# A change to a kernel

A Trainium2 kernel in Tile. Each change is traced through the code before it is run; then its result is given, and at the end why.

## The inputs

From the reference program:

~~~python
D_MODEL = 2048
BATCH = 1
SEQ = 512
DEPTH = 1
CTX_LEN = 256
GRID_W = 64
HEAD_DIM = 128
DA_HEADS = 8
DA_HALF = HEAD_DIM // 2
MLA_HEADS = 8
MLA_NOPE = 128
MLA_ROPE = 64
MLA_V = 128
Q_RANK = 384
KV_RANK = 256
ROPE_DIM = 64
ROPE_BASE = 10000.0
D_FF = 5632
CONV_W = 3
N_MOD = 6
EPS = 1e-6
Q_BLOCK = 128
DA_WIDTH = DA_HEADS * HEAD_DIM
MLA_WIDTH = MLA_HEADS * MLA_V
MIX_WIDTH = DA_WIDTH + MLA_WIDTH
MLA_QK = MLA_NOPE + MLA_ROPE
IN_WIDTH = 3 * DA_WIDTH + Q_RANK + KV_RANK + MLA_ROPE
DA_SCALE = 1.0 / math.sqrt(DA_HALF)
MLA_SCALE = 1.0 / math.sqrt(MLA_QK)
kernel_name = "hybrid_diffattn_mla_convffn_dit_layer"
_drawn_inputs = setup_inputs
def setup_inputs(seed: int = 0) -> dict:
    key = jax.random.key(seed)
    ks = jax.random.split(key, 24)
    f32 = jnp.float32
    def nrm(k, shape, fan_in, gain=1.0):
        return (gain * fan_in ** -0.5) * jax.random.normal(k, shape, f32)
    def gain(k, shape):
        return 1.0 + 0.05 * jax.random.normal(k, shape, f32)
    L = DEPTH
    return {
        "x": jax.random.normal(ks[0], (BATCH, SEQ, D_MODEL), f32),
        "c": jax.random.normal(ks[1], (BATCH, D_MODEL), f32),
        "ctx": jax.random.normal(ks[2], (BATCH, CTX_LEN, D_MODEL), f32),
        "c_ctx": jax.random.normal(ks[3], (D_MODEL,), f32),
        "w_ada": nrm(ks[4], (L, D_MODEL, N_MOD * D_MODEL), D_MODEL, 0.5),
        "b_ada": 0.02 * jax.random.normal(ks[5], (L, N_MOD * D_MODEL), f32),
        "norm1_w": gain(ks[6], (L, D_MODEL)),
        "w_in": nrm(ks[7], (L, D_MODEL, IN_WIDTH), D_MODEL),
        "q_norm_w": gain(ks[8], (L, Q_RANK)),
        "kv_norm_w": gain(ks[9], (L, KV_RANK)),
        "w_uq": nrm(ks[10], (L, Q_RANK, MLA_HEADS * MLA_QK), Q_RANK),
        "w_ukv": nrm(ks[11], (L, KV_RANK, MLA_HEADS * (MLA_NOPE + MLA_V)), KV_RANK),
        "lambda_q1": 0.1 * jax.random.normal(ks[12], (L, DA_HALF), f32),
        "lambda_k1": 0.1 * jax.random.normal(ks[13], (L, DA_HALF), f32),
        "lambda_q2": 0.1 * jax.random.normal(ks[14], (L, DA_HALF), f32),
        "lambda_k2": 0.1 * jax.random.normal(ks[15], (L, DA_HALF), f32),
        "subln_w": gain(ks[16], (L, HEAD_DIM)),
        "w_o": nrm(ks[17], (L, MIX_WIDTH, D_MODEL), MIX_WIDTH),
        "norm2_w": gain(ks[18], (L, D_MODEL)),
        "w_up": nrm(ks[19], (L, D_MODEL, 2 * D_FF), D_MODEL),
        "conv_w": nrm(ks[20], (L, CONV_W, D_FF), CONV_W),
        "conv_b": 0.02 * jax.random.normal(ks[21], (L, D_FF), f32),
        "w_down": nrm(ks[22], (L, D_FF, D_MODEL), D_FF),
        "final_w": gain(ks[23], (D_MODEL,)),
    }
def setup_inputs(seed=0):
    import zlib
    import numpy as np
    out = dict(_drawn_inputs(seed))
    spreads = {}
    factors = {'norm1_w': 8.0,
     'q_norm_w': 8.0,
     'kv_norm_w': 8.0,
     'w_uq': 3.329,
     'lambda_q1': 7.862,
     'lambda_k1': 3.184,
     'lambda_q2': 64.0,
     'lambda_k2': 7.039,
     'subln_w': 6.104,
     'norm2_w': 3.615,
     'conv_b': 8.0}
    for name, (base, spread) in spreads.items():
        noise = np.random.default_rng([zlib.crc32(name.encode()), seed]).standard_normal(out[name].shape)
        drawn = base * np.exp(spread * noise) if base else spread * noise
        out[name] = __import__('jax').numpy.asarray(drawn.astype(out[name].dtype))
    for name, factor in factors.items():
        out[name] = (out[name] * factor).astype(out[name].dtype)
    return out
~~~

## The kernel

This version passes the check below. Parts that the changes do not touch are left out, as marked.

~~~python
import math
from contextlib import ExitStack
import concourse.bass as bass
import concourse.tile as tile
from concourse import mybir
from concourse.masks import make_identity
from concourse._compat import with_exitstack
F32 = mybir.dt.float32
F32R = mybir.dt.float32r
BF16 = mybir.dt.bfloat16
AF = mybir.ActivationFunctionType
ALU = mybir.AluOpType
AX = mybir.AxisListType
PSUM = bass.MemoryType.PSUM
P = 128
D = 2048
KT = D // P
T = 512
C = 256
TT = T + C
GRID_W = 64
# ... lines 22 to 29 left out
NKEY = TT // P
NQT = T // P
FC = 4
# ... lines 33 to 44 left out
def layer_kernel(ctx: ExitStack, tc: tile.TileContext, small, rope, c_row, cc_row, x_t, ctx_t, ada, ada_k,
                 w_g0, w_f, w_v, w_uqn, w_uqr, w_ukv, w_o, w_up0, w_up, w_dn, out_t):
    nc = tc.nc
    pe, ve, sc, gp = nc.tensor, nc.vector, nc.scalar, nc.gpsimd
    cst = ctx.enter_context(tc.tile_pool(name="cst", bufs=1))
    dram = ctx.enter_context(tc.tile_pool(name="dram", bufs=1, space=bass.MemoryType.DRAM))
# ... lines 51 to 53 left out
    def nm(s):
        n[0] += 1
        return f"{s}{n[0]}"
# ... lines 57 to 61 left out
    def split(dst_h, dst_l, src, scale=None):
        if scale is None:
            sc.copy(dst_h, src)
            ve.tensor_tensor(dst_l, src, dst_h.bitcast(F32), op=ALU.subtract)
        else:
            sc.mul(dst_h, src, scale)
            ve.scalar_tensor_tensor(out=dst_l, in0=src, scalar=scale, in1=dst_h.bitcast(F32),
                                    op0=ALU.mult, op1=ALU.subtract)
    def wraw(src, cols=1024):
        raw = wrp.tile([P, 1024], F32, tag="wr", name=nm("wr"))
        nc.sync.dma_start(raw[:, :cols], src)
        return raw
    def wblock(src, cols=1024):
        raw = wraw(src, cols)
        hi = wp.tile([P, 1024], F32R, tag="wh", name=nm("wh"), bufs=3)
        lo = wp.tile([P, 1024], F32R, tag="wl", name=nm("wl"), bufs=3)
        split(hi[:, :cols], lo[:, :cols], raw[:, :cols])
        return hi, lo
    def split_tiles(pool, tags, shape, bufs, src, scale=None):
        hl = [pool.tile(shape, F32R, tag=g, name=nm(g), bufs=bufs) for g in tags]
        split(hl[0], hl[1], src, scale)
        return hl
    def mm3(out, st, mv, start, stop, skip=False):
        kw = {"skip_group_check": True} if skip else {}
# ... lines 86 to 89 left out
    sm.tile([P, 64], F32, name="edge")
# ... lines 91 to 101 left out
    ones32 = cst.tile([P, P], F32, name="ones32")
    ve.memset(ones32, 1.0)
    epst = cst.tile([P, 1], F32, name="epst")
    ve.memset(epst, EPS)
    modx = cst.tile([P, 96], F32, name="modx")
    modc = cst.tile([P, 16], F32, name="modc")
    a1 = cst.tile([P, 2 * KT], F32, name="a1")
    b1 = cst.tile([P, KT], F32, name="b1")
    a2 = cst.tile([P, KT], F32, name="a2")
    neglam = cst.tile([P, 1], F32, name="neglam")
    subs = cst.tile([P, 1], F32, name="subs")
    silu_c = dram.tile([1, D], F32, name="silu_c")
    q0_d = dram.tile([2, P, T], F32, name="q0_d")
    cq_d = [dram.tile([2, P, T], F32, name=f"cq_d{i}") for i in range(3)]
    ckv_d = [dram.tile([2, P, TT], F32, name=f"ckv_d{i}") for i in range(2)]
    x1_d = [dram.tile([P, T], F32, name=f"x1_d{i}") for i in range(KT)]
# ... lines 118 to 124 stand in the diff
        ve.stream_shuffle(t2, ps, mask=[i ^ 16 for i in range(32)])
        ve.tensor_tensor(t2, t2, ropet[:, 1, :], op=ALU.mult)
        ve.tensor_tensor(out, out, t2, op=ALU.add)
    def exp_ln_tables():
        tc.keep_in_program_order(sc.preload_act_table_set("natural_log_exp_and_others"))
    def rstd(out, ssq, dim, t1, t2):
        sc.activation(out, ssq, AF.Ln, bias=epst, scale=1.0 / dim)
        sc.activation(out, out, AF.Exp, scale=-0.5)
        ve.tensor_scalar(out=t1, in0=ssq, scalar1=1.0 / dim, scalar2=EPS, op0=ALU.mult, op1=ALU.add)
        ve.scalar_tensor_tensor(out=t2, in0=out, scalar=-0.5, in1=out, op0=ALU.mult, op1=ALU.mult)
        ve.tensor_tensor(t2, t2, t1, op=ALU.mult)
        ve.scalar_tensor_tensor(out=out, in0=t2, scalar=1.5, in1=out, op0=ALU.add, op1=ALU.mult)
    def gemv(pool, j, srcs, bufs=2, queue=None):
        w = pool.tile([P, D], F32, tag="ada", name=nm("ada"), bufs=bufs)
        (queue or nc.sync).dma_start(w, ada[j])
        for i, (vec, dst) in enumerate(srcs):
            junk = w if i == len(srcs) - 1 else pool.tile([P, D], BF16, tag="junk", name=nm("junk"), bufs=1)
            ve.tensor_tensor_reduce(out=junk, in0=w, in1=vec, op0=ALU.mult, op1=ALU.add, scale=1.0,
# ... lines 143 to 147 left out
    def c2k(dt=F32):
        return hcp.tile([P, 512], dt, tag="c2k", name=nm("c2k"))
    wp = ctx.enter_context(tc.tile_pool(name="wp", bufs=3, reuse_waits="tile"))
    wrp = tc.alloc_tile_pool(name="wrp", bufs=2, reuse_waits="tile")
    cbp = tc.alloc_tile_pool(name="cbp", bufs=1)
    cb = cbp.tile([P, D], F32, name="cb")
    sp_ = tc.alloc_tile_pool(name="sp", bufs=1, reuse_waits="tile")
    ccb = sp_.tile([P, D], F32, name="ccb")
    st = tc.alloc_tile_pool(name="st", bufs=1, side="right", reuse_waits="tile")
    KA, NU = 8, KT // 2
    KB = ((4, 5, 6, 7, 0, 1, 2, 3), tuple(range(8)))
    wsrc = ([w_f[0, hf] for hf in range(2)] + [w_v[0, kb] for kb in KB[0]]
            + [w_f[f, hf] for f in (*range(1, 7), 14, 15, 16) for hf in range(2)]
            + [w_v[1, kb] for kb in KB[1]] + [w_f[7 + h, hf] for h in range(7) for hf in range(2)])
# ... lines 162 to 169 left out
    def low(i):
        ve.tensor_tensor(hl_w[i][1], raw_w.pop(i), hl_w[i][0].bitcast(F32), op=ALU.subtract)
# ... lines 172 to 178 left out
    hx, hc, xs, cs, g0w, rows = [], [], [], [], [], {}
# ... lines 180 to 186 left out
    tables = "natural_log_exp_and_others"
    def high(hl, t, b=None):
        if b is None:
            sc.copy(hl[0], t)
        else:
            sc.activation(hl[0], t, AF.Identity, bias=b)
    def rest(hl, t, b=None):
        if b is None:
            ve.tensor_tensor(hl[1], t, hl[0].bitcast(F32), op=ALU.subtract)
        else:
            ve.scalar_tensor_tensor(out=hl[1], in0=t, scalar=b, in1=hl[0].bitcast(F32), op0=ALU.add, op1=ALU.subtract)
    row_order = [*range(KA, KT), *range(KA)]
    due = [(kt, i) for kt in row_order for i in range(2)]
    def row_load(kt):
        rows[kt] = sp_.tile([P, D], F32, tag="ada", name=nm("ada"), bufs=2)
        gp.dma_start(rows[kt], ada[kt])
    def row_sums(count, upto=None):
        while due and (count > 0 or upto is not None and row_order.index(due[0][0]) <= row_order.index(upto)):
            kt, i = due.pop(0)
            count -= 1
            w = rows[kt]
            vec, m = ((cb, modx), (ccb, modc))[i]
            out = w if i else sp_.tile([P, D], BF16, tag="junk", name=nm("junk"), bufs=1)
            ve.tensor_tensor_reduce(out=out, in0=w, in1=vec, op0=ALU.mult, op1=ALU.add, scale=1.0,
                                    scalar=col("b_ada", kt), accum_out=m[:, kt:kt + 1])
            n_ = row_order.index(kt) + 2
            if i and n_ < KT:
                row_load(row_order[n_])
    with tc.manual_schedule(engines=every):
        cpad = st.tile([P, KT, 32], F32, name="cpad")
        gp.memset(cpad, 0.0)
        for kt in range(KT):
            xs.append(a2k())
            nc.sync.dma_start(xs[kt], x_t[kt])
        wks = {}
        def scale_load(u):
            wks[u] = []
            for j in range(8):
                wk = st.tile([P, 2, 2 * P], F32, tag="adak", name=nm("adak"), bufs=9)
                nc.sync.dma_start(wk, ada_k[u, j // 4][:, (j % 4) * 2:(j % 4) * 2 + 2])
                wks[u].append(wk)
        def scale_products(u):
            a_ = acc[:, (u % 2) * 256:(u % 2) * 256 + 256]
            for j in range(4):
                for c in range(4):
                    pe.matmul(a_[32 * c:32 * c + 32], cpad[:, 4 * j + c], wks[u][2 * j + c // 2][:, c % 2],
                              start=j == 0, stop=j == 3)
        def scale_row(u):
            row = st.tile([P, 2 * P], F32, tag="row", name=nm("row"), bufs=1)
            sc.copy(row, acc[:, (u % 2) * 256:(u % 2) * 256 + 256])
            return row
        def scale_turn(u, row):
            a_ = acc[:, (u % 2) * 256:(u % 2) * 256 + 256]
            for i in range(2):
                pe.matmul(a_[:, 2 * i:2 * i + 2], row[:, i * P:(i + 1) * P], sel, start=True, stop=True)
        def scale_out(u):
            a_ = acc[:, (u % 2) * 256:(u % 2) * 256 + 256]
            for i in range(2):
                kt = 2 * u + i
                ve.tensor_scalar(out=a1[:, 2 * kt:2 * kt + 2], in0=a_[:, 2 * i:2 * i + 2], scalar1=b1[:, kt:kt + 1],
# ... lines 247 to 256 stand in the diff
            ve.tensor_tensor(sel, sel, ident[:, j:j + 2], op=ALU.add)
        ve.tensor_scalar(out=b1, in0=smt[:, OFF["b_ada"] + 16:OFF["b_ada"] + 32], scalar1=1.0, scalar2=None,
                         op0=ALU.add)
        for i in range(2):
            o = OFF["lam"] + 128 * i
            ve.tensor_tensor_reduce(out=lt, in0=smt[:, o:o + 64], in1=smt[:, o + 64:o + 128], op0=ALU.mult,
                                    op1=ALU.add, scale=1.0, scalar=0.0, accum_out=ls[:, i:i + 1])
        g0b = [b_tile() for _ in range(4)]
        acc = g0b[3]
        g0s = [s_tile(), s_tile()]
        lat0 = [g0s[0][:, :512], g0s[0][:, 512:], g0s[1][:, :512], g0s[1][:, 512:], g0b[0]]
        ctx0 = [g0b[1][:, :C], g0b[1][:, C:], g0b[2][:, :C], g0b[2][:, C:]]
        tmp = [sp_.tile([P, D], F32, tag="ada", name=nm("tmp"), bufs=2) for _ in range(2)]
        spare = sp_.tile([P, 1024], F32, tag="junk", name="spare", bufs=1)
        rinv = [st.tile([P, n_], F32, name=f"rinv{n_}") for n_ in (T, C)]
        def sum_square(i, j, x):
            s = tmp[i][:, :512]
            if j == 0:
                sc.square(s, x)
                return
            if i:
                sq = (spare[:, :512], tmp[0][:, 1536:])[j % 2]
# ... lines 279 to 304 stand in the diff
            if kt % 2 == 0:
                chl[kt // 2] = c2k(F32R), c2k(F32R)
            o = (kt % 2) * C
            hx.append((a2k(F32R), a2k(F32R)))
            hc.append(tuple(t[:, o:o + C] for t in chl[kt // 2]))
            hs[kt] = st.tile([P, TT], F32, tag="h", name=nm("h"), bufs=3)
        def parts(kt, i):
            c, hl, m = ((slice(0, T), hx[kt], modx), (slice(T, TT), hc[kt], modc))[i]
            return hl, hs[kt][:, c], m[:, kt:kt + 1] if kt >= KA else None
        def scaled(kt, i):
            x = cs[kt // 2][:, (kt % 2) * C:(kt % 2 + 1) * C] if i else xs[kt]
            ve.scalar_tensor_tensor(out=parts(kt, i)[1], in0=x, scalar=a1[:, 2 * kt + i:2 * kt + i + 1], in1=rinv[i],
                                    op0=ALU.mult, op1=ALU.mult)
        def g0_high(raw):
            g0w.append([wp.tile([P, 1024], F32R, tag=g, name=nm(g), bufs=3) for g in ("wh", "wl")])
# ... lines 320 to 328 stand in the diff
                if 1 in which and f < 4:
                    mm3(ctx0[f], w, hc[kt], kt == 0 and f % 2 == 0, kt == KT - 1, skip=True)
        for kt in range(2):
            tokens(kt)
            scaled(kt, 0)
        for kt in range(2):
            g0_high(raws_[kt])
            high(*parts(kt, 0))
# ... lines 337 to 363 stand in the diff
                tokens(kt)
                for i in range(2):
                    scaled(kt, i)
            for kt, raw in zip(pair, raws_):
                if kt >= KA:
                    row_sums(0, kt)
                for i in range(2):
                    high(*parts(kt, i))
                    rest(*parts(kt, i))
# ... lines 373 to 412 stand in the diff
    kv = tc.alloc_tile_pool(name="kv", bufs=1, side="right", reuse_waits="tile")
    kvs = tc.alloc_tile_pool(name="kvs", bufs=2, side="right", reuse_waits="tile")
    gv = iter([64 + i for i in range(16)] + [32 + i for i in range(16)] + [48 + i for i in range(16)]
              + [80 + i for i in range(16)])
    def next_gemv(pool, count, queue=None):
        for _ in range(count):
            j = next(gv, None)
            if j is not None:
                gemv(pool, j, [(cb, modx)], queue=queue)
    def gemvs(count):
        return lambda: next_gemv(sp_, count, gp)
    def rtmp(dt=F32):
        return kv.tile([P, T], dt, tag="rt", name=nm("rt"), bufs=2)
    def raw_tile(s, dt=F32):
        return kv.tile([P, TT], dt, tag="lt", name=nm(s), bufs=5)
    def raw_query(dt=F32):
        return kv.tile([P, T], dt, tag="rq", name=nm("rq"), bufs=1)
    def pair_tiles():
        return [kvs.tile([P, TT], F32R, tag=g, name=nm(g)) for g in ("kh", "kl")]
# ... lines 432 to 434 left out
    def keys(dst, lat, co, between=None):
        k = rtmp()
        hl = pair_tiles()
        sc.copy(hl[0][:, T:], co)
        apply_rope(k, lat, rtmp)
        sc.copy(hl[0][:, :T], k)
        ve.tensor_tensor(hl[1][:, T:], co, hl[0][:, T:].bitcast(F32), op=ALU.subtract)
        if between:
            between()
        ve.tensor_tensor(hl[1][:, :T], k, hl[0][:, :T].bitcast(F32), op=ALU.subtract)
        put(dst, hl)
    def stacked_queries(pool, q, scale, bufs=2):
        if pool is kvs:
            qs = [t[:, :T] for t in pair_tiles()]
        else:
            qs = [pool.tile([P, T], F32R, tag=f"qs{i}", name=nm("qs"), bufs=bufs) for i in range(2)]
        for i, (r, o) in enumerate(((lo, hi), (hi, lo))):
# ... lines 452 to 462 left out
    raws, nrm, ac = {}, {}, []
    def with_bias(f):
        t = raws[f]
        for c, i in ((slice(0, T), 0), (slice(T, TT), 1)):
# ... lines 467 to 469 left out
    def kept_keys(dst, f, between=None):
        t = with_bias(f)
        keys(dst, t[:, :T], t[:, T:], between)
    def first_query():
        q = rtmp()
        apply_rope(q, with_bias(4), rtmp)
        put(q0_d, stacked_queries(kvs, q, DA_SCALE))
    def squares(name, ts, tmps):
        nrm[name] = ts, tmps
        for t, q in zip(ts, tmps):
            sc.square(q, t)
    def square_sums(name, s):
        ts, tmps = nrm[name]
        n_ = tmps[0].shape[1]
        for i, q in enumerate(tmps):
            for c0, c1 in ((0, T), (T, n_)):
                if c1 > c0:
                    pe.matmul(s[:, c0:c1], ones32, q[:, c0:c1], start=i == 0, stop=i == len(tmps) - 1)
        nrm[name] = ts, tmps[0], s[:, :n_]
    def norm_root(name, dim):
        ts, r, s = nrm[name]
        n_ = r.shape[1]
        for c0, c1 in ((0, T), (T, n_)):
            if c1 > c0:
                rstd(r[:, c0:c1], s[:, c0:c1], dim, rtmp()[:, :c1 - c0], rtmp()[:, :c1 - c0])
    def norm_out(name, wname, i, dst):
        ts, r, s = nrm[name]
        t = ts[i]
        ve.scalar_tensor_tensor(out=t, in0=t, scalar=col(wname, i), in1=r, op0=ALU.mult, op1=ALU.mult)
# ... lines 499 to 516 stand in the diff
        wh, wl = hl_w.pop(len(steps))
        groups = [order] if type(order) is tuple else [(i,) for i in order]
        for g in groups:
            for j in range(8):
                kt = hf * 8 + j
                w = (wh[:, j * P:(j + 1) * P], wl[:, j * P:(j + 1) * P])
                if 0 in g:
                    mm3(lat, w, hx[kt], kt == 0, kt == KT - 1)
                if 1 in g and co is not None:
                    mm3(co, w, hc[kt], kt == 0, kt == KT - 1)
    def value_block(half, vo, n_, last):
        wh, wl = hl_w.pop(len(steps))
        order = [(j, t) for t in last for j in range(2)] if n_ == 7 else [(j, t) for j in range(2) for t in range(NKEY)]
        for j, t in order:
            kt = KB[half][n_] * 2 + j
            w = (wh[:, j * 512:(j + 1) * 512], wl[:, j * 512:(j + 1) * 512])
            src, o = (hx[kt], t * P) if t < 4 else (hc[kt], (t - 4) * P)
            mm3(vo[t], (src[0][:, o:o + P], src[1][:, o:o + P]), w, n_ == 0 and j == 0, n_ == 7 and j == 1)
    def step(block, *tasks):
        i = len(steps)
        block()
        cast(i + 2)
        for k, task in enumerate(tasks or [lambda: None]):
            task()
            if k == 0:
# ... lines 542 to 547 stand in the diff
            raws["b"] = t[:, :KA * 32].rearrange("p (k i) -> p k i", i=32), t[:, 256:768], t[:, 768:1024]
            gp.memset(raws["b"][0], 0.0)
# ... lines 550 to 573 stand in the diff
    def bias_turn():
        for row, a in zip(raws["b"][1:], ac):
            for i in range(row.shape[1] // P):
                pe.matmul(a[:, 2 * i:2 * i + 2], row[:, i * P:(i + 1) * P], sel, start=True, stop=True)
    def bias_out():
        for n_, c in enumerate((8, 4)):
            ve.tensor_copy(beta[:, 8 * n_:8 * n_ + c], ac[n_][:, :c])
    with tc.manual_schedule(engines=every):
        raws[4] = keep(lat0[4], None, raw_query())
# ... lines 583 to 603 stand in the diff
                fs[f] = b_tile(), (b_tile() if f == 1 else s_tile())[:, :C]
            half_feature(fs[f], hf)
        def latent(i, hf):
            if hf == 0:
                fs["q", i] = b_tile(), None
            half_feature(fs["q", i], hf)
        def feature_keys(f, between=None):
            return lambda: keys(k_d[f + 2] if f < 6 else kr_d, *fs[f], between)
        def block(f, hf, *more):
            def emit():
                feature(f, hf)
# ... lines 615 to 630 stand in the diff
        step(block(4, 1), bias_out, lambda: kept_keys(k_d[0], 2, gemvs(1)))
        step(block(5, 0), feature_keys(4), first_query)
        def ckv_squares():
            squares("ckv", [with_bias(i) for i in range(2)], [raw_tile("nq") for _ in range(2)])
        step(block(5, 1), lambda: kept_keys(k_d[1], 3, gemvs(1)))
        step(block(6, 0), feature_keys(5, gemvs(1)), ckv_squares)
        square_sums("ckv", s_tile())
        step(block(6, 1), lambda: kept_keys(k_d[2], 5), lambda: norm_root("ckv", KVR))
        cqs = []
        def keep_cq(i):
            cqs.append(keep(*fs["q", i])[:, :T])
        step(lambda: latent(0, 0), *[lambda i=i: norm_out("ckv", "kvn", i, ckv_d) for i in range(2)])
        step(lambda: latent(0, 1), feature_keys(6))
        step(lambda: latent(1, 0), gemvs(1), lambda: keep_cq(0), gemvs(1))
        step(lambda: latent(1, 1), gemvs(1))
        step(lambda: latent(2, 0), gemvs(1), lambda: keep_cq(1))
        step(lambda: latent(2, 1), gemvs(1))
        s0, s1 = s_tile(), s_tile()
        v1 = [b_tile(), s0[:, :512], s0[:, 512:], s1[:, :512], s1[:, 512:], b_tile()]
        def cq_squares():
            keep_cq(2)
            squares("cq", cqs, [raw_tile("nq")[:, :T], raw_tile("nq")[:, :T], rtmp()])
        final = (1, 2, 3, 4, 0, 5)
        def values(n_):
            return lambda: value_block(1, v1, n_, final)
        step(values(0), gemvs(1), cq_squares, gemvs(1))
        step(values(1), gemvs(1))
        square_sums("cq", b_tile())
        step(values(2), gemvs(1), lambda: norm_root("cq", QR), gemvs(1))
        step(values(3), *[lambda i=i: norm_out("cq", "qn", i, cq_d) for i in range(3)], gemvs(1))
        step(values(4), gemvs(1), gemvs(1))
        step(values(5), gemvs(1), gemvs(1))
        step(values(6), gemvs(1), gemvs(1))
        sp_.release()
# ... lines 665 to 673 left out
        klz = [dk.tile([P, 2, TT], F32R, name=nm("klz")) for _ in range(2)]
        def da_keys(h):
            ks = dk.tile([P, 2, TT], F32R, tag="ks", name=nm("ks"), bufs=2)
# ... lines 677 to 690 left out
        for t, hl in zip(final, staged):
            put_value(1, v1, t, hl)
        wready.extend(hl_w.pop(NBLK + i) for i in range(2))
        raw_w["next"] = NBLK + 2
    ve.tensor_tensor(neglam, ls[:, 1:2], ls[:, 0:1], op=ALU.subtract)
    ve.tensor_scalar(out=neglam, in0=neglam, scalar1=-LAMBDA_INIT, scalar2=None, op0=ALU.add)
    ve.tensor_scalar(out=subs, in0=col("sub"), scalar1=1.0 - LAMBDA_INIT, scalar2=None, op0=ALU.mult)
    kvs.release()
# ... lines 699 to 702 left out
    def scores_softmax(mms, pool, tag, bufs, l):
        s = s_tile()
        for c0, c1 in ((0, T), (T, TT)):
            for i, (a, b) in enumerate(mms):
                pe.matmul(s[:, c0:c1], a, b[:, c0:c1], start=i == 0, stop=i == len(mms) - 1)
        m = sm.tile([P, 1], F32, tag="m", name=nm("m"), bufs=4)
        ve.tensor_reduce(out=m, in_=s[:, :TT], axis=AX.X, op=ALU.max, negate=True)
        p = pool.tile([P, TT], F32, tag=tag, name=nm(tag), bufs=bufs)
        sc.activation(p, s[:, :TT], AF.Exp, bias=m, accum_out=l)
        return p
    def weighted_values(pool, ws, v, dst, last=False):
        po = b_tile("po", 1)
        for kt in range(NKEY):
# ... lines 716 to 719 left out
            mm3(po, v(kt), (wth, wtl), kt == 0, kt == NKEY - 1)
# ... lines 721 to 724 left out
    def da_queries(h):
# ... lines 726 to 728 left out
        for hf in range(2):
            wh, wl = next_block()
            for j in range(8):
                w = (wh[:, j * P:(j + 1) * P], wl[:, j * P:(j + 1) * P])
                mm3(lat, w, hx[hf * 8 + j], hf + j == 0, hf * 8 + j == KT - 1)
        ahead(2)
        q = da_rtmp()
        apply_rope(q, lat, da_rtmp)
        return stacked_queries(dk, q, DA_SCALE)
    def da_head(h, qs):
# ... lines 739 to 745 stand in the diff
            l = sm.tile([P, 2], F32, tag="l", name=nm("l"), bufs=4)
            ps = [scores_softmax([(qs[i][:, c], ks[:, i]), (qs[i][:, c], kl[:, i])], da, f"p{i}", (8, 3)[i],
                                 l[:, i:i + 1]) for i in range(2)]
            rl = sm.tile([P, 2], F32, tag="rl", name=nm("rl"), bufs=4)
            ve.reciprocal(rl, l)
            gp.tensor_scalar(out=ps[1], in0=ps[1], scalar1=rl[:, 1:2], scalar2=neglam, op0=ALU.mult, op1=ALU.mult)
            ve.scalar_tensor_tensor(out=ps[0], in0=ps[0], scalar=rl[:, 0:1], in1=ps[1], op0=ALU.mult, op1=ALU.add)
            ws.append(ps[0])
        weighted_values(da, ws, lambda kt: (v[:, 0, kt], v[:, 1, kt]), o)
# ... lines 755 to 759 left out
    def latents(src, width):
        hl = [mc.tile([P, width], F32R, name=nm("cn")) for _ in range(2)]
# ... lines 762 to 765 left out
    ckvn = [latents(d, TT) for d in ckv_d]
    ma = tc.alloc_tile_pool(name="ma", bufs=1, side="right", reuse_waits="tile")
    def latent_pair(pr):
# ... lines 769 to 779 left out
        def queries_keys(i):
# ... lines 781 to 784 left out
            qn.append(split_tiles(ma, ("qnh", "qnl"), [P, T], 2, po, MLA_SCALE))
            t = [ma.tile([P, TT], F32R, tag=g, name=nm(g), bufs=2) for g in ("knh", "knl")]
            for c0, c1 in ((0, T), (T, TT)):
# ... lines 788 to 791 left out
                split(t[0][:, c0:c1], t[1][:, c0:c1], po)
# ... lines 793 to 817 left out
        q, rs, t2 = (mb.tile([P, T], F32, tag=g, name=nm(g), bufs=1) for g in ("sq", "sr", "s2"))
# ... lines 819 to 822 left out
        pe.matmul(po, ones32, q, start=True, stop=True)
        rstd(rs, po, P, mb.tile([P, T], F32, tag="sq", name=nm("s1"), bufs=1), t2)
        ve.scalar_tensor_tensor(out=oraw[h], in0=oraw[h], scalar=subs, in1=rs, op0=ALU.mult, op1=ALU.mult)
# ... lines 826 to 855 left out
    wo = tc.alloc_tile_pool(name="wo", bufs=1, reuse_waits="tile")
    cb = wo.tile([P, D], F32, name="cb2")
    nc.sync.dma_start(cb, silu_c.to_broadcast([P, D]))
    osp = []
    for h in range(16):
        hl = a2k(F32R), q2k(F32R)
        split(hl[0], hl[1], oraw[h])
        osp.append(hl)
    def add_square(pool, ss, x, first):
        if first:
            sc.square(ss, x)
        else:
            q = pool.tile([P, T], F32, tag="sq", name=nm("sq"), bufs=2)[:, :x.shape[1]]
            sc.square(q, x)
            gp.tensor_tensor(out=ss, in0=ss, in1=q, op=ALU.add)
    def token_norm(pool, ss, last):
        n = ss.shape[1]
        po = b_tile()[:, :n]
        pe.matmul(po, ones32, ss, start=True, stop=False)
        for i, x in enumerate(last):
            q = pool.tile([P, T], F32, tag="h", name=nm("sq"), bufs=5)[:, :n]
            sc.square(q, x)
            pe.matmul(po, ones32, q, start=False, stop=i == len(last) - 1)
        r = pool.tile([P, T], F32, tag="nr", name=nm("nr"), bufs=1)[:, :n]
        t1, t2 = (pool.tile([P, T], F32, tag="h", name=nm("n"), bufs=5)[:, :n] for _ in range(2))
        rstd(r, po, D, t1, t2)
        return r
    x1, ss = [], wo.tile([P, T], F32, name="ss")
    for g in range(4):
        if g % 2:
            outs = [b_tile() for _ in range(4)]
        else:
            s0, s1 = s_tile(), s_tile()
            outs = [s0[:, :512], s0[:, 512:], s1[:, :512], s1[:, 512:]]
        for kb in range(8):
            if kb != 7 if g else kb > 2:
                next_gemv(wo, 1)
            wh, wl = wblock(w_o[g, kb])
            order = [(j, i) for j in range(2) for i in range(4)]
            for j, i in sorted(order, key=lambda t: t[1]) if kb == 7 else order:
                kt, o = kb * 2 + j, j * 512 + i * P
                mm3(outs[i], (wh[:, o:o + P], wl[:, o:o + P]), osp[kt], kt == 0, kt == 15)
        for i in range(4):
            dt = g * 4 + i
            xr = wo.tile([P, T], F32, tag="xr", name=nm("xr"), bufs=3)
            nc.sync.dma_start(xr, x_t[dt])
            x = b2k()
            ve.scalar_tensor_tensor(out=x, in0=outs[i], scalar=modx[:, 32 + dt:33 + dt], in1=xr,
                                    op0=ALU.mult, op1=ALU.add)
            x1.append(x)
            gp.dma_start(x1_d[dt], x)
            if g < 3:
                add_square(wo, ss, x, dt == 0)
    for dt in range(KT):
        ve.scalar_tensor_tensor(out=a2[:, dt:dt + 1], in0=modx[:, 64 + dt:65 + dt], scalar=1.0,
                                in1=col("n2", dt), op0=ALU.add, op1=ALU.mult)
    db = sm.tile([P, 8], F32, name="db")
    ve.tensor_tensor(db, modx[:, 56:64], modx[:, 48:56], op=ALU.add)
# ... lines 914 to 919 left out
    hp = tc.alloc_tile_pool(name="hp", bufs=1, side="right", reuse_waits="tile")
    h0, h1 = slice(0, HT), slice(HT, T)
    r = token_norm(hp, ss, x1[12:])
    def half(t):
        return t[:, h0], t[:, h1]
    hf, hx, t1, t2, t3, t4 = ([None] * KT for _ in range(6))
    def normed(kt):
        b = modx[:, 48 + kt:49 + kt]
        h = hf[kt] = hp.tile([P, T], F32, tag="h", name=nm("h"), bufs=5)
        ve.scalar_tensor_tensor(out=h, in0=x1[kt], scalar=a2[:, kt:kt + 1], in1=r, op0=ALU.mult, op1=ALU.mult)
        hx[kt] = (a2k(F32R), q2k(F32R) if kt >= 8 else hp.tile([P, T], F32R, tag="h12", name=nm("h12"), bufs=8))
        for t, c in zip(hx[kt], (h0, h1)):
            hh, hl = half(t)
            sc.activation(hh, h[:, c], AF.Identity, bias=b)
            ve.scalar_tensor_tensor(out=hl, in0=h[:, c], scalar=b, in1=hh.bitcast(F32), op0=ALU.add, op1=ALU.subtract)
    spare = [tp.tile([P, T], F32R, tag="tp", name=nm("tp")) for _ in range(8)]
    def sums(j):
        a, c, b = hf[j], hf[j + 8], modx[:, 56 + j:57 + j]
        d1, d2 = (hp.tile([P, HT], F32, tag="d", name=nm("d"), bufs=2) for _ in range(2))
        def put_away(t, src):
            t[j] = q2k(F32R) if t is t1 else spare.pop(0) if spare else b2k(F32R)
            split(*half(t[j]), src)
        ve.scalar_tensor_tensor(out=d1, in0=c[:, h1], scalar=db[:, j:j + 1], in1=a[:, h1], op0=ALU.add, op1=ALU.add)
        ve.scalar_tensor_tensor(out=d2, in0=d1, scalar=modx[:, 48 + j:49 + j], in1=a[:, h0], op0=ALU.subtract,
                                op1=ALU.subtract)
# ... lines 945 to 947 left out
        ve.scalar_tensor_tensor(out=d1, in0=c[:, h0], scalar=b, in1=d2, op0=ALU.add, op1=ALU.subtract)
# ... lines 949 to 956 left out
        for n_, kb in enumerate(order):
# ... lines 958 to 974 left out
        sc.activation(t, g, AF.Identity, scale=col("cw", NFT + ft), bias=col("cb", ft))
# ... lines 976 to 978 left out
        ve.scalar_tensor_tensor(out=t[:, 1:], in0=g[:, :T - 1], scalar=col("cw", ft), in1=t[:, 1:],
                                op0=ALU.mult, op1=ALU.add)
        ve.scalar_tensor_tensor(out=t[:, :T - 1], in0=g[:, 1:], scalar=col("cw", 2 * NFT + ft), in1=t[:, :T - 1],
                                op0=ALU.mult, op1=ALU.add)
# ... lines 983 to 987 left out
        ve.tensor_tensor(t, t, u, op=ALU.mult)
        hl = [ff.tile([P, T], F32R, tag=g_, name=nm(g_), bufs=5) for g_ in ("ah", "al")]
# ... lines 990 to 992 left out
        ve.tensor_tensor(hl[1], t, hl[0].bitcast(F32), op=ALU.subtract)
# ... lines 994 to 1019 left out
    for ft in PAIRS:
        for k in range(7):
            jobs.append(("p", ft, k))
            c, n_ = ft // FC, (ft % FC) * 7 + k
# ... lines 1024 to 1040 left out
    with tc.manual_schedule(engines={mybir.EngineType.PE, mybir.EngineType.Activation, mybir.EngineType.DVE,
# ... lines 1042 to 1217 left out
        def block(dp, th, fs):
            if fs[0] == 0:
                po[dp, th] = b_tile(*next(banks[th]))
            t = po[dp, th]
            for i in range(2):
                for f in fs:
                    o = (f % 2) * 256 + i * P
                    mm3(t[:, HS[i]], [w[:, o:o + P] for w in ew[dp][f // 2]],
                        [a[:, HS[th]] for a in acts[NFT - FC + f]], i == 0 and f == 0, f == FC - 1, skip=True)
# ... lines 1227 to 1232 left out
        ss, late = {}, {0: [], 1: []}
# ... lines 1234 to 1319 left out
def _rope_tables(np):
    rows = T // GRID_W
    inv = np.float32(10000.0) ** (-np.arange(16, dtype=np.float32) / np.float32(16))
    row = np.repeat(np.arange(rows), GRID_W).astype(np.float32)
# ... lines 1324 to 1330 left out
def _layout(np, i):
    c = np.ascontiguousarray
    cols = lambda v: v.reshape(-1, P).T
# ... lines 1334 to 1387 left out
~~~

## The check

Each version is built for the chip and then run in the instruction-level simulator with its race detector on. The run must end, and the outputs must be finite and agree with the reference within bounds. A version can fail by a data race, a semaphore race, a deadlock, NaN or inf, wrong values, a read of memory that it has not written, or a refusal by the build. The simulator fills memory that was never written with NaN and refuses most reads of bytes that still belong to an earlier tile. Tile gives a tile its slot at its first write; tiles of one tag take their slots in the order in which the code first writes them, while other ready work may be reordered; a deadlock over slots is found when the kernel is built. The race detector takes semaphore waits and drains, with what follows from them, as order. Queue order serves between TensorE's matmuls and transposes, except in the row-tile case below; on another engine it does not order a compute instruction's write after an earlier compute instruction's read, whatever the distance. It also counts as data races, when nothing orders them, two engines on one PSUM bank and 32-partition quadrant, reads included; two matmuls from different row tiles of one tiling mode into one bank and quadrant; and two Pool instructions in which different Q7 cores both read or both write the same 16 partitions, the cores being counted from each operand's start partition. A wait on an engine's compute instruction covers its earlier compute instructions. Most reads of SBUF or PSUM bytes last written under another tensor's name are refused, padding included.

## Change 1, to the kernel above

~~~diff
--- before.py
+++ after.py
@@ -118,7 +118,7 @@
     o_d = [dram.tile([P, T], F32, name=f"o_d{h}") for h in range(NH)]
     kr_d = dram.tile([2, P, TT], F32, name="kr_d")
     k_d = [dram.tile([2, P, TT], F32, name=f"k_d{h}") for h in range(NH)]
-    v_d = [dram.tile([4, P, 2, NKEY, P], F32, name=f"v_d{i}") for i in range(2)]
+    v_d = [dram.tile([2, NKEY, P, 512], F32, name=f"v_d{i}") for i in range(2)]
     def apply_rope(out, ps, tmp):
         t2 = tmp()
         ve.tensor_tensor(out, ps, ropet[:, 0, :], op=ALU.mult)
@@ -247,10 +247,11 @@
                                  scalar2=col("n1", kt), op0=ALU.add, op1=ALU.mult)
         scale_load(0)
         raws_ = [wraw(w_g0[kt], 640) for kt in range(2)]
-        for i in range(8):
-            cs.append(c2k())
-            nc.sync.dma_start(cs[i], ctx_t[i])
-        scale_load(1)
+        def ctx_load(n_):
+            for i in n_:
+                cs.append(c2k())
+                nc.sync.dma_start(cs[i], ctx_t[i])
+        ctx_load(range(4))
         sc.activation(cpad[:, :, 0:2], smt[:, OFF["cc"]:OFF["cc"] + 2 * KT].rearrange("p (k i) -> p k i", i=2), AF.Silu)
         ve.tensor_tensor(sel, ident[:, 0:2], ident[:, 32:34], op=ALU.add)
         for j in (64, 96):
@@ -279,26 +280,34 @@
             else:
                 sq = wp.tile([P, 1024], F32, tag=("wh", "wl")[j % 2], name=nm("sq"), bufs=3)[:, :512]
             sc.square(sq, x)
-            if j < (15, 7)[i]:
-                ve.tensor_tensor(s, s, sq, op=ALU.add)
+            if i == 0 and j > 11:
+                pe.matmul(g0b[1], ones32, sq, start=j == 12, stop=False)
+                if j == KT - 1:
+                    pe.matmul(g0b[1], ones32, s, start=False, stop=True)
                 return
-            if i:
-                ts = [(t[:, c], ctx0[2]) for t in (s, sq) for c in (slice(0, C), slice(C, 2 * C))]
-            else:
-                ts = [(s, g0b[1]), (sq, g0b[1])]
-            for n_, (t, out) in enumerate(ts):
-                pe.matmul(out, ones32, t, start=n_ == 0, stop=n_ == len(ts) - 1)
+            ve.tensor_tensor(s, s, sq, op=ALU.add)
+        def ctx_sum():
+            for h_ in range(2):
+                pe.matmul(ctx0[2], ones32, tmp[1][:, h_ * C:(h_ + 1) * C], start=h_ == 0, stop=h_ == 1)
+        def keep_warm(count, cols):
+            for _ in range(count):
+                pe.matmul(lat0[0][:, :cols], ones32, cpad.rearrange("p k i -> p (k i)")[:, :cols], start=True, stop=True)
         def root(i):
             n_ = (T, C)[i]
             rstd(rinv[i], (g0b[1], ctx0[2])[i], D, tmp[i][:, 512:512 + n_], tmp[i][:, 1024:1024 + n_])
+        keep_warm(7, 512)
         for kt in range(KT):
             sum_square(0, kt, xs[kt])
         sc.preload_act_table_set(tables)
+        scale_products(0)
+        scale_load(1)
+        ctx_load(range(4, 8))
+        keep_warm(2, 256)
         root(0)
-        scale_products(0)
         row = scale_row(0)
         scale_turn(0, row)
         scale_out(0)
+        keep_warm(8, 256)
         sc.activation(ls, ls, AF.Exp)
         hs, chl = {}, {}
         def tokens(kt):
@@ -320,9 +329,9 @@
             sc.copy(g0w[-1][0][:, :640], raw[:, :640])
         def g0_low(kt, raw):
             ve.tensor_tensor(g0w[kt][1][:, :640], raw[:, :640], g0w[kt][0][:, :640].bitcast(F32), op=ALU.subtract)
-        def g0_mm(kt, which):
+        def g0_mm(kt, which, fs=(4, 0, 1, 2, 3)):
             wh, wl = g0w[kt]
-            for f in (4, 0, 1, 2, 3):
+            for f in fs:
                 w = (wh[:, f * P:(f + 1) * P], wl[:, f * P:(f + 1) * P])
                 if 0 in which:
                     mm3(lat0[f], w, hx[kt], kt == 0, kt == KT - 1)
@@ -337,27 +346,60 @@
             g0_low(kt, raws_[kt])
             rest(*parts(kt, 0))
         raws_ = [wraw(w_g0[kt], 640) for kt in (2, 3)]
+        g0_mm(0, (0,))
+        scale_products(1)
+        scale_load(2)
         nc.sync.dma_start(cb, c_row.to_broadcast([P, D]))
         nc.sync.dma_start(ccb, cc_row.to_broadcast([P, D]))
-        g0_mm(0, (0,))
-        g0_mm(1, (0,))
-        for i in range(8):
+        for i in range(4):
             sum_square(1, i, cs[i])
+        row = scale_row(1)
+        g0_mm(1, (0,), (4, 0))
+        scale_turn(1, row)
+        g0_mm(1, (0,), (1, 2, 3))
+        for kt in (2, 3):
+            tokens(kt)
+        for i in range(4, 6):
+            sum_square(1, i, cs[i])
+        scale_out(1)
+        scaled(2, 0)
+        for i in range(6, 8):
+            sum_square(1, i, cs[i])
+        g0_high(raws_[0])
+        high(*parts(2, 0))
+        g0_low(2, raws_[0])
+        rest(*parts(2, 0))
+        ctx_sum()
         root(1)
+        g0_mm(2, (0,))
+        scale_products(2)
         for kt in range(2):
             scaled(kt, 1)
         for kt in range(2):
             high(*parts(kt, 1))
             rest(*parts(kt, 1))
-        scale_products(1)
-        row = scale_row(1)
         g0_mm(0, (1,))
-        scale_turn(1, row)
-        scale_out(1)
         g0_mm(1, (1,))
+        row = scale_row(2)
+        scale_turn(2, row)
+        g0_high(raws_[1])
+        scaled(3, 0)
+        high(*parts(3, 0))
+        g0_low(3, raws_[1])
+        rest(*parts(3, 0))
+        scale_out(2)
+        for kt in (2, 3):
+            scaled(kt, 1)
+        for kt in (2, 3):
+            high(*parts(kt, 1))
+            rest(*parts(kt, 1))
+        for wide in (cb, ccb):
+            sc.activation(wide, wide, AF.Silu)
+        sc.preload_act_table_set(tables)
         gp.tensor_copy(gate, ccb[:, 0:1])
         for kt in row_order[:2]:
             row_load(kt)
+        gp.dma_start(silu_c, cb[0:1])
         def next_tokens(u):
             pair = (2 * u + 2, 2 * u + 3)
             for kt in pair:
@@ -373,40 +415,32 @@
                 hs.pop(kt)
                 g0_high(raw)
                 g0_low(kt, raw)
-        for u in range(NU):
+        for u in range(1, NU):
             if u + 2 < NU:
                 scale_load(u + 2)
-            if u == 0:
+            if u == 1:
                 nc.sync.dma_start(ropet, rope)
-            elif u + 1 < NU:
+            if u + 1 < NU:
                 raws_ = [wraw(w_g0[kt], 640) for kt in (2 * u + 2, 2 * u + 3)]
-            if u:
-                g0_mm(2 * u, (0, 1))
+            g0_mm(2 * u, (0, 1) if u > 1 else (1,))
             if u + 2 < NU:
                 scale_products(u + 2)
-            if u:
-                g0_mm(2 * u + 1, (0, 1))
+            g0_mm(2 * u + 1, (0, 1))
             if u + 1 < NU:
                 next_tokens(u)
             if u + 2 < NU:
                 row = scale_row(u + 2)
                 scale_turn(u + 2, row)
-            if u == 0:
-                for wide in (cb, ccb):
-                    sc.activation(wide, wide, AF.Silu)
-                sc.preload_act_table_set(tables)
-                gp.dma_start(silu_c, cb[0:1])
-            elif u < NU - 1:
-                row_sums(3)
+            if u < NU - 1:
+                row_sums(3 if u < 5 else 2)
             else:
                 for i in range(2):
                     load(i)
                 for i in range(2):
                     cast(i)
-                    row_sums(2)
                     low(i)
                     load(i + 2)
-                row_sums(1)
+                    row_sums(2)
             if u + 2 < NU:
                 scale_out(u + 2)
     st.release()
@@ -499,18 +533,26 @@
         hl = [g[:, :r.shape[1]] for g in pair_tiles()]
         split(hl[0], hl[1], t)
         put(dst[i], hl)
-    def add_shift(kts):
+    def add_shift(kts, between=None):
+        late = []
         for kt in kts:
-            for hl, m, n_ in ((hx[kt], modx, T), (hc[kt], modc, C)):
-                t = rtmp()[:, :n_]
-                ve.tensor_tensor(t, hl[0].bitcast(F32), hl[1].bitcast(F32), op=ALU.add)
-                high(hl, t, m[:, kt:kt + 1])
-                rest(hl, t, m[:, kt:kt + 1])
+            t = kvs.tile([P, TT], F32, tag="kh", name=nm("sh"))
+            for hl, m, c in ((hx[kt], modx, slice(0, T)), (hc[kt], modc, slice(T, TT))):
+                ve.tensor_tensor(t[:, c], hl[0].bitcast(F32), hl[1].bitcast(F32), op=ALU.add)
+                high(hl, t[:, c], m[:, kt:kt + 1])
+                late.append((hl, t[:, c], m[:, kt:kt + 1]))
+            if len(late) > 2:
+                for _ in range(2):
+                    rest(*late.pop(0))
+        if between:
+            between()
+        for p in late:
+            rest(*p)
     def put_value(half, vo, t, hl=None):
-        hl = [g[:, :512].rearrange("p (h d) -> p h d", h=4) for g in hl or pair_tiles()]
-        split(hl[0], hl[1], vo[t].rearrange("p (h d) -> p h d", h=4))
+        hl = [g[:, :512] for g in hl or pair_tiles()]
+        split(hl[0], hl[1], vo[t])
         for i, g in enumerate(hl):
-            nc.sync.dma_start(v_d[half][:, :, i, t].rearrange("h p d -> p h d"), g.bitcast(F32))
+            nc.sync.dma_start(v_d[half][i, t], g.bitcast(F32))
     steps = []
     def half_feature(out, hf, order=(0, 1)):
         lat, co = out
@@ -542,6 +584,14 @@
                 low(i + 2)
                 load(i + 4)
         steps.append(i)
+    bw = {}
+    def bias_load(n_):
+        bw[n_] = sp_.tile([P, D], F32, tag="ada", name=nm("bw"), bufs=2)
+        if n_ == 3:
+            gp.dma_start(bw[n_][:, :1024], w_f[0, 0])
+        else:
+            for i, kt in enumerate(range(3 * n_, min(3 * n_ + 3, KA))):
+                gp.dma_start(bw[n_][:, i * 640:(i + 1) * 640], w_g0[kt])
     def bias_products(n_):
         if n_ == 0:
             t = sp_.tile([P, 1024], F32, tag="junk", name=nm("bias"), bufs=1)
@@ -550,24 +600,17 @@
             for i, m in enumerate((modx, modc)):
                 ve.tensor_copy(raws["b"][0][:, :, i], m[:, :KA])
             ac.extend(b_tile() for _ in range(2))
-        spad = raws["b"][0]
-        w = sp_.tile([P, D], F32, tag="ada", name=nm("bw"), bufs=2)
-        if n_ < 3:
-            kts = range(3 * n_, min(3 * n_ + 3, KA))
-            for i, kt in enumerate(kts):
-                gp.dma_start(w[:, i * 640:(i + 1) * 640], w_g0[kt])
-            for i, kt in enumerate(kts):
-                r = slice(32 * (kt % 4), 32 * (kt % 4) + 32)
-                o = i * 640
-                pe.matmul(ac[0][r], spad[:, kt], w[:, o:o + 512], start=kt < 4, stop=kt >= KA - 4)
-                pe.matmul(ac[1][r, :P], spad[:, kt], w[:, o + 512:o + 640], start=kt < 4, stop=kt >= KA - 4,
+        spad, w = raws["b"][0], bw[n_]
+        for i, kt in enumerate(range(3 * n_, min(3 * n_ + 3, KA)) if n_ < 3 else range(KA)):
+            r = slice(32 * (kt % 4), 32 * (kt % 4) + 32)
+            edge = {"start": kt < 4, "stop": kt >= KA - 4}
+            if n_ == 3:
+                pe.matmul(ac[1][r, P:2 * P], spad[:, kt], w[:, kt * P:(kt + 1) * P], start=False, stop=kt >= KA - 4,
                           skip_group_check=True)
-            return
-        gp.dma_start(w[:, :1024], w_f[0, 0])
-        for kt in range(KA):
-            r = slice(32 * (kt % 4), 32 * (kt % 4) + 32)
-            pe.matmul(ac[1][r, P:2 * P], spad[:, kt], w[:, kt * P:(kt + 1) * P], start=False, stop=kt >= KA - 4,
-                      skip_group_check=True)
+                continue
+            o = i * 640
+            pe.matmul(ac[0][r], spad[:, kt], w[:, o:o + 512], **edge)
+            pe.matmul(ac[1][r, :P], spad[:, kt], w[:, o + 512:o + 640], skip_group_check=True, **edge)
     def bias_rows():
         for row, a in zip(raws["b"][1:], ac):
             sc.copy(row, a[:, :row.shape[1]])
@@ -583,21 +626,23 @@
         for f in (2, 3, 0, 1):
             raws[f] = keep(lat0[f], ctx0[f])
         e = b_tile(), s_tile()[:, :C]
-        step(lambda: half_feature(e, 0, [0, 1]), lambda: row_sums(2))
+        step(lambda: half_feature(e, 0, [0, 1]), lambda: row_sums(2), lambda: row_sums(1))
         step(lambda: half_feature(e, 1, [1, 0]), lambda: row_sums(2), lambda: row_sums(1))
         raws[5] = keep(*e)
         s0, s1 = s_tile(), s_tile()
         v0 = [b_tile(), s0[:, :512], s0[:, 512:], s1[:, :512], s1[:, 512:], b_tile()]
         first = (0, 5, 1, 2, 3, 4)
-        plan = ([lambda: row_sums(2), lambda: row_sums(1), lambda: add_shift([0])],
-                [lambda: row_sums(1), lambda: add_shift([1, 2])],
-                [lambda: add_shift([3, 4, 5])],
-                [lambda: add_shift([6, 7]), gemvs(1)],
-                [gemvs(1), gemvs(1)], [gemvs(1), gemvs(1)], [gemvs(1), gemvs(1)], [gemvs(1), gemvs(1)])
+        plan = ([lambda: row_sums(2), lambda: row_sums(1)],
+                [lambda: add_shift([0], lambda: row_sums(2))],
+                [lambda: add_shift([1], lambda: row_sums(2))],
+                [lambda: add_shift([2, 3, 4])],
+                [lambda: add_shift([5, 6], gemvs(1))],
+                [lambda: add_shift([7], gemvs(1)), gemvs(1)],
+                [gemvs(1), gemvs(1)], [gemvs(1), gemvs(1)])
         for n_ in range(8):
             step(lambda: value_block(0, v0, n_, first), *plan[n_])
-        def lay(ts):
-            return [lambda t=t: put_value(0, v0, t) for t in ts]
+        def lay(t, own=False):
+            return lambda: put_value(0, v0, t, [rtmp(F32R), rtmp(F32R)] if own else None)
         fs = {}
         def feature(f, hf):
             if hf == 0:
@@ -615,16 +660,19 @@
                 for m in more:
                     m()
             return emit
-        a, b, c, d, e_, f_ = lay(first)
-        step(block(1, 0), a, b, gemvs(1), c)
-        step(block(1, 1), d, gemvs(1), e_, f_, gemvs(1))
-        step(block(2, 0), feature_keys(1, gemvs(1)))
+        step(block(1, 0), lay(0), lay(5), gemvs(1), lay(1, True))
+        step(block(1, 1), lay(2), lay(3), gemvs(1), lay(4, True))
+        bias_load(0)
+        step(block(2, 0), gemvs(1), feature_keys(1))
         bias_products(0)
+        bias_load(1)
         step(block(2, 1), gemvs(1), gemvs(1))
         bias_products(1)
+        bias_load(2)
         step(block(3, 0), feature_keys(2, gemvs(1)))
         bias_products(2)
-        step(block(3, 1), gemvs(1))
+        bias_load(3)
+        step(block(3, 1), gemvs(1), gemvs(1))
         bias_products(3)
         bias_rows()
         step(block(4, 0, bias_turn), feature_keys(3, gemvs(1)))
@@ -739,7 +787,9 @@
         ks, kl = da_keys(h) if h else keys0
         v = da.tile([P, 2, NKEY, P], F32R, tag="v", name=nm("v"), bufs=2)
         o = da.tile([P, T], F32, tag="o", name=nm("o"), bufs=2)
-        nc.sync.dma_start(v.bitcast(F32), v_d[h // 4][h % 4])
+        for i in range(2):
+            nc.sync.dma_start(v[:, i].bitcast(F32),
+                              v_d[h // 4][i][:, :, h % 4 * P:(h % 4 + 1) * P].rearrange("t p d -> p t d"))
         ws = []
         for qt in range(NQT):
             c = slice(qt * P, (qt + 1) * P)
~~~

### Trace

1. Hunks in order.
- `v_d` becomes `[2, NKEY, P, 512]` in DRAM.
- Prologue: `ctx_load` splits the `cs` loads, and `scale_load(1)` moves after `scale_products(0)` (tag "adak", 9 slots).
- `sum_square`: `g0b[1]` now takes squares 12 to 15 plus `s`. `ctx_sum` writes `ctx0[2]`. `keep_warm` writes `lat0[0]` from `ones32` and `cpad`.
- `g0_mm` gains `fs`.
- The work of turn u = 0 is unrolled (`hs`, `g0w`, `raws_`, `acc`, the Silu of `cb` and `ccb`, `silu_c`).
- The loop starts at u = 1, and the `row_sums` counts change.
- `add_shift` uses kvs tag "kh". `put_value` writes 512-wide rows.
- `bias_load` is separated from `bias_products` (tag "ada", 2 slots).
- `plan`, `lay` and the steps around blocks 1 to 3 are rewritten, with a different number of `gemvs`.
- `da_head` reads `v_d` with two DMAs.

2. `v_d`. Writer: `v_d[half][i, t]`, a `[P, 512]` block from `hl[i][:, :512]`. Reader: `v_d[h // 4][i][:, :, h % 4 * P:(h % 4 + 1) * P].rearrange("t p d -> p t d")`, shape `[P, 6, 128]`, into `v[:, i]` of the same shape. For h = 5, half 1 is read at columns 128 to 255, the second head of that half. All six t and both i are written. The partition is dim 0 on the SBUF side. It agrees.

3. Square sums. For i = 0, j = 0..11 accumulate in `s`; j = 12 goes to `g0b[1]` with start, 13 to 15 without, and at j = 15 `s` closes the group. Sixteen squares are counted once each. For i = 1 all eight land in `tmp[1][:, :512]`, and `ctx_sum` adds its two 256-column halves, which are the two kt of each `cs`. `root(1)` follows `ctx_sum`. Correct.

4. `keep_warm`. Is `cpad` written and is the target free? `gp.memset(cpad, 0.0)` fills all 512 columns, and the Silu writes its columns before the first call. `lat0[0]` holds nothing yet; every call precedes `g0_mm(0, (0,))`, whose first product has start. The Trainium skill's PSUM page says a start matmul clears the bits and overwrites, so nothing of the warm-up survives.

5. `acc`. The order is products(0), row, turn, out; then products(1), row(1), turn(1), out(1); then products(2) to out(2). The loop at u = 1 does `scale_products(3)`, and u = 5 does 7. Each u of 0..7 runs once, and the two 256-column halves alternate. "adak": load(1) needs products(0), load(2) needs products(1), load(3) needs products(2) at the latest; each comes earlier in the code. No cycle.

6. Slots of the unrolled part. "h" has 3: `hs[0]`, `hs[1]`, `hs[2]`; `scaled(3, 0)` needs `hs[0]`, whose last readers are `high` and `rest` of `parts(0, 1)`, already emitted. "wh"/"wl" have 3: `g0w[3]` needs `g0w[0]`, last read by `g0_mm(0, (1,))`, earlier. At u = 1, `g0w[4]` and `g0w[5]` need `g0w[1]` and `g0w[2]`, last read by `g0_mm(1, (1,))` and `g0_mm(2, (1,))`, both earlier. "wr" has 2: raws 2 and 3 end at `g0_low(3, raws_[1])`, before raws 4 and 5. `row_load` needs `tmp[0]` and `tmp[1]`; `root(1)` is past. These close.

7. g0 products. Latent: kt 0, 1 and 2 run with `(0,)` before the loop; u = 1 runs `g0_mm(2, (1,))` and `g0_mm(3, (0, 1))`; later turns run both. Every kt meets each side once, starts at 0 and stops at 15. The split of kt = 1 into `(4, 0)` and `(1, 2, 3)` covers five f.

8. `row_sums`. There are 32 entries. u = 1..4 give 12, u = 5 gives 14, u = 6 is forced to 16 by `row_sums(0, 15)` and reaches 18, u = 7 gives 22. The two e steps give 28, plan 0 gives 31, plan 1 the last. `add_shift([0])` needs entries up to 18, `add_shift([7])` up to 32. Both are met before.

9. `add_shift` and kvs. For `[2, 3, 4]`, after kt = 3 `late` has 4 items and two are popped, which ends the first "kh" tile before kt = 4 writes the third. Does the shift come before its value block? Block n_ = 4 takes kt 0 and 1 (plans 1 and 2), 5 takes 2 and 3 (plan 3), 6 takes 4 and 5 (plans 3 and 4), 7 takes 6 and 7 (plans 4 and 5). Yes.

10. `bias_load`. `bw[0]` and a gemv weight share the two "ada" slots. `bias_products(0)` ends `bw[0]` before `bias_load(1)`, and so on. If a gemv weight had to await `bias_products(1)`, PE could still reach it, since those products need only `bw[1]` and earlier data. n_ = 2 loads kt 6 and 7, as its products read. It closes.

11. Gemv count. `gv` holds 64 indices: 64..79, 32..47, 48..63, 80..95. Does every `modx` column still get written?
- Before: plan 1 + 8 = 9; steps (1,0) 1, (1,1) 2, (2,0) 1, (2,1) 2, (3,0) 1, (3,1) 1: 17.
- After: plan 4 gives 1, plan 5 gives 2, plans 6 and 7 give 2 each: 7; (1,0) 1, (1,1) 1, (2,0) 1, (2,1) 2, (3,0) 1, (3,1) 2: 15.
- Unchanged later steps: block(4,0) 1, (4,1) 1, (5,1) 1, (6,0) 1; latents 2 + 1 + 1 + 1; values 2 + 1 + 2 + 1 + 2 + 2 + 2. Sum 21.
- `w_o` loop, `if kb != 7 if g else kb > 2`: 5 for g = 0, 7 for each of g = 1, 2, 3. Sum 26.

Before: 17 + 21 + 26 = 64, exactly the list. After: 15 + 21 + 26 = 62.

12. What is missed? The last two indices, 94 and 95. `modx` is otherwise written by `row_sums` (columns 0 to 15) and by gemv through `accum_out`; no printed line memsets it. Columns 32 to 47 and 48 to 79 still come in time: at the start of `w_o`, 36 are done, covering 64..79, 32..47 and 48..51, and the rest up to 79 come before `a2` and `db`. Columns 80 to 95 are the sixth modulation, the feed-forward gate, and 94 and 95 serve the last two output tiles. The lines that read them are left out, as are 914 to 919, where a drain could stand. The old total of exactly 64 speaks against one, since `cb` had to be reloaded as "cb2" for the `w_o` calls, and `next(gv, None)` raises nothing when the list is short or long.

13. What would the read show? `modx` lies in `cst`, with bufs=1 and opened first, so no earlier tile's bytes are there. Never-written bytes hold NaN, and the gate multiplies them into the last two tiles of the output.

14. Ranking. Slots, PSUM groups and the new DRAM layout close. The fault found is the gate columns 94 and 95, left unwritten on every schedule unless an unseen line drains `gv`. Forecast: NaN reaches the output through those two columns.

Verdict before the run: it produces NaN or inf (chance of passing: 23 in 100).

### Result

The version read memory that it had not written, or went out of bounds.

~~~text
RuntimeError: Attempt to read data for sbuf tensor modx_89 (id: 11) accessed memory that's uninitialized
~~~

## Trying a fix

Steps 11 and 12 found it: 62 `gemv` calls for the 64 indices of `gv` leave columns 94 and 95 of `modx`, the message's tensor, unwritten. Two calls must return; the `w_o` loop's g = 0 turn has three free turns before the gate is read, outside the rearranged steps.

~~~diff
--- before.py
+++ after.py
@@ -939,5 +939,5 @@
             outs = [s0[:, :512], s0[:, 512:], s1[:, :512], s1[:, 512:]]
         for kb in range(8):
-            if kb != 7 if g else kb > 2:
+            if kb != 7:
                 next_gemv(wo, 1)
             wh, wl = wblock(w_o[g, kb])
~~~

Each g now makes 7 calls, so the printed total is 15 + 21 + 28 = 64 and columns 94 and 95 are written. The new calls at kb = 1 and 2, with one at kb = 0 in excess of none, read "cb2", loaded earlier; recounted, g = 0 goes from 5 to 7 calls. The "ada" slots stay two and are freed in order. A race or another fault hidden behind the refused read remains the main risk. Chance of passing: 80 in 100.

The patched version passed the check.

The run confirms that 64 calls clear the refused read; the patched version was not run on a chip. The patch cures the fault. "The new calls at kb = 1 and 2, with one at kb = 0 in excess of none" is wrong: g = 0 gains 0, 1 and 2 and loses 7. Its calls no longer hold off until kb = 3. Two more `gemvs(1)` in `plan` would also restore the total.

## Why change 1 failed

The deciding rule comes from the code: each call takes one index from `gv`, and no printed line checks that the list has been used up, so too few calls raise nothing and leave its end undone. The default in `next(gv, None)` matters only for calls in excess. Before the change the printed calls matched the indices exactly, with none to spare.

A chip would be harmed (not run): the two columns would hold whatever SBUF contained, and whatever consumes them would be wrong.

The trace in hindsight. The forecast named the real cause but the wrong form of failure. Steps 11 and 12 hold and decide it.

Step 13 is false: "the gate multiplies them into the last two tiles of the output"; the simulator refused the read of `modx` as uninitialized. Step 14 is false likewise: "NaN reaches the output"; the run stopped at that read.

Step 12 rested on left-out lines for the reader and for a possible drain of `gv`. The message names no columns, but the patched version passed with the calls of g = 0, now seven in place of five, as its one difference, which bears out the count and speaks against a drain.

To carry over. When a change moves or drops calls that draw from a shared iterator, recount all calls against the list's length, and expect the simulator to refuse most reads of an SBUF column that was never written, as it did here.
